# A change to a kernel

A Trainium2 kernel in Tile for eight cores. Each change is traced through the code before it is run; then its result is given, and at the end why.

## The inputs

From the reference program:

~~~python
D_MODEL = 1024
BATCH = 1
SEQ = 2048
DEPTH = 1
CTX_LEN = 256
GRID_W = 64
CHUNK = 64
N_DIR = 2
GLA_HEADS = 4
GLA_DK = 64
GLA_DV = 128
GLA_RANK = 16
GLA_TAU = 16.0
GLA_QK = GLA_HEADS * GLA_DK
GLA_V = GLA_HEADS * GLA_DV
GDN_HEADS = 4
GDN_DK = 128
GDN_DV = 128
GDN_QK = GDN_HEADS * GDN_DK
GDN_V = GDN_HEADS * GDN_DV
CONV_K = 3
CONV_CH = 2 * GDN_QK + GDN_V
EPS = 1e-6
SPLIT_SIZES = (GLA_QK, GLA_QK, GLA_V, GLA_V, N_DIR * GLA_RANK,
               GDN_QK, GDN_QK, GDN_V, GDN_V, N_DIR * GDN_HEADS, N_DIR * GDN_HEADS,
               2 * D_MODEL)
D_IN = sum(SPLIT_SIZES)
kernel_name = 'hybrid_gla_gdn_prefix_dit_block'
_drawn_inputs = setup_float32
def setup_float32(seed: int = 0) -> dict:
    key = jax.random.key(0)
    ks = jax.random.split(key, 24)
    def nrm(k, shape, scale):
        return jax.random.normal(k, shape, jnp.float32) * scale
    dt = jnp.exp(jax.random.uniform(ks[13], (DEPTH, N_DIR, GDN_HEADS), jnp.float32, np.log(1e-3), np.log(1e-1)))
    return {
        'x': nrm(ks[0], (BATCH, SEQ, D_MODEL), 1.0),
        'c': nrm(ks[1], (BATCH, D_MODEL), 1.0),
        'ctx': nrm(ks[2], (BATCH, CTX_LEN, D_MODEL), 1.0),
        'c_ctx': nrm(ks[3], (D_MODEL,), 1.0),
        'w_mod': nrm(ks[4], (DEPTH, D_MODEL, 3 * D_MODEL), 0.5 * D_MODEL ** -0.5),
        'b_mod': nrm(ks[5], (DEPTH, 3 * D_MODEL), 0.02),
        'norm_g': 1.0 + nrm(ks[6], (DEPTH, D_MODEL), 0.05),
        'w_in': nrm(ks[7], (DEPTH, D_MODEL, D_IN), D_MODEL ** -0.5),
        'gla_up': nrm(ks[8], (DEPTH, N_DIR, GLA_RANK, GLA_QK), GLA_RANK ** -0.5),
        'gla_ub': nrm(ks[9], (DEPTH, N_DIR, GLA_QK), 0.1),
        'gla_onorm': 1.0 + nrm(ks[10], (DEPTH, GLA_DV), 0.05),
        'gdn_conv': nrm(ks[11], (DEPTH, CONV_K, CONV_K, CONV_CH), 1.0 / CONV_K),
        'gdn_a_log': jnp.log(jax.random.uniform(ks[12], (DEPTH, N_DIR, GDN_HEADS), jnp.float32, 1.0, 16.0)),
        'gdn_dt_bias': dt + jnp.log(-jnp.expm1(-dt)),
        'gdn_onorm': 1.0 + nrm(ks[14], (DEPTH, GDN_DV), 0.05),
        'w_gla_out': nrm(ks[15], (DEPTH, GLA_V, D_MODEL), GLA_V ** -0.5),
        'w_gdn_out': nrm(ks[16], (DEPTH, GDN_V, D_MODEL), GDN_V ** -0.5),
        'b_gate': nrm(ks[17], (DEPTH, 2 * D_MODEL), 0.1),
        'w_o': nrm(ks[18], (DEPTH, D_MODEL, D_MODEL), D_MODEL ** -0.5),
        'final_g': 1.0 + nrm(ks[19], (D_MODEL,), 0.05),
    }
def setup_float32(seed=0):
    import zlib
    import numpy as np
    out = dict(_drawn_inputs(seed))
    spreads = {}
    factors = {'ctx': 8.0,
     'c_ctx': 8.0,
     'b_mod': 4.245,
     'norm_g': 4.161,
     'gla_up': 2.947,
     'gla_ub': 8.0,
     'gla_onorm': 8.0,
     'gdn_a_log': 3.315,
     'gdn_onorm': 8.0,
     'b_gate': 8.0}
    for name, (base, spread) in spreads.items():
        noise = np.random.default_rng([zlib.crc32(name.encode()), seed]).standard_normal(out[name].shape)
        drawn = base * np.exp(spread * noise) if base else spread * noise
        out[name] = __import__('jax').numpy.asarray(drawn.astype(out[name].dtype))
    for name, factor in factors.items():
        out[name] = (out[name] * factor).astype(out[name].dtype)
    return out
def setup_inputs():
    return {k: jnp.asarray(v).astype(jnp.bfloat16) for k, v in setup_float32(0).items()}
~~~

## The kernel

This version passes the check below. Parts that the changes do not touch are left out, as marked.

~~~python
import contextlib
import numpy as np
import ml_dtypes
from concourse import bass, mybir
from concourse.libnrt import (
    TRN2_NUM_CORES_PER_NODE as NODE,
    PhysicalAddress,
    get_dma_mask_from_physical,
    logical_to_physical_core_id,
)
from concourse.kernels.custom_comms.operand import DstId, remote_transfer
BF = mybir.dt.bfloat16
F32 = mybir.dt.float32
F16 = mybir.dt.float16
U16 = mybir.dt.uint16
A = mybir.ActivationFunctionType
OP = mybir.AluOpType
DBG = None
NCH = 18
EPS = 1e-6
def input_shard_spec():
    return {
        "w_mod": (None, None, ("core_a", "core_b", "hbm")),
        "x": (None, "hbm", None),
    }
def _consts():
# ... lines 27 to 55 left out
    for hs in (8, 4, 2, 1):
        u.append((s // (2 * hs) == t // (2 * hs)) & (s % (2 * hs) < hs) & (t % (2 * hs) >= hs))
    u.append(s == t)
    def pack(d, dt):
        off, parts, at = {}, [], 0
        for k, v in d.items():
            off[k] = (at, v.shape[1])
            at += v.shape[1]
            parts.append(np.asarray(v, np.float32))
        return np.concatenate(parts, 1).astype(dt), off
    cb, ob = pack(b, ml_dtypes.bfloat16)
    cf, of = pack(f, np.float32)
# ... lines 68 to 79 left out
def _peer(arm, rank):
    lg = arm.logical - arm.logical % 8 + rank
    return logical_to_physical_core_id(lg % NODE, arm.node_id_4 & 1, trn_type="TRN2")
def _engines(ps, pds):
    per = 16 // len(pds)
    free, out = 0xFFFF, {}
    for pd in sorted(pds, key=lambda p: bin(get_dma_mask_from_physical(ps, p)).count("1")):
        ok = get_dma_mask_from_physical(ps, pd) & free
        mine = [e for e in range(16) if ok >> e & 1][:per]
        assert len(mine) == per
        out[pd] = sum(1 << e for e in mine)
        free &= ~out[pd]
    return out
def kernel(tc, ins, outs):
    nc = tc.nc
    PE, DV, AC, PO, SY = nc.tensor, nc.vector, nc.scalar, nc.gpsimd, nc.sync
    G8 = [list(range(8))]
    pid = SY.partition_id()
    hd = pid // 2
# ... lines 99 to 102 left out
    def dbg(name, ap):
        if DBG is not None and name in DBG:
            d = nc.dram_tensor("dbg_" + name, list(ap.shape), ap.dtype)
            SY.dma_start(out=d[tuple(slice(None) for _ in ap.shape)], in_=ap)
    def send(c, targets, moves):
        for arm in tc.SwitchCoreId([mybir.EngineType.Pool], n=2 * NODE):
            r = arm.logical % 8
            peers = [_peer(arm, t) for t in targets(r)]
            eng = _engines(arm.pa.phys, peers)
            for sem, dst, src in moves:
                tr = []
                for pd in peers:
                    pa = PhysicalAddress.from_phys(pd)
                    tr.append(remote_transfer(dst_ids=[DstId(rid=pa.rid, pnc=pa.pnc)], dma_engine_mask=eng[pd],
                                              remote_sem=sem.sem, src=src, dst=dst(r)))
                c.remote_dma_fused(tr)
    cb, ob, cf, of, cu, dd = _consts()
    with contextlib.ExitStack() as st:
        sb = st.enter_context(tc.sbuf_pool(name="sb", bufs=1))
        tmp = st.enter_context(tc.sbuf_pool(name="tmp", bufs=2))
        mid = st.enter_context(tc.sbuf_pool(name="mid", bufs=1))
        mt = st.enter_context(tc.sbuf_pool(name="mt", bufs=2))
        ps = st.enter_context(tc.psum_pool(name="ps", bufs=2))
        flip = [0]
        BANKS = {"C": 2, "O": 1, "X": 2, "Y": 2, "L": 1}
        def bank(tag="S", dt=F32):
            if tag in "SF":
                flip[0] += 1
                tag = ("CYOCY" if tag == "S" else "YLYLY")[flip[0] % 5]
            nb = BANKS[tag]
            return ps.tile([128, 512 if dt == F32 else 1024], dt, name="b" + tag, tag=tag, bufs=nb)
        def order(ins, prev):
            tc.add_manual_dep(ins.ins, prev.ins.name,
                              mybir.DependencyInfo(mybir.DependencyClass.NoSync, mybir.DependencyReason.DATA), reason="act tables")
        era = {"set": 0, "load": None, "users": []}
        def act(out, in_, func, **kw):
            want = {A.Tanh: 0, A.Ln: 6}[func]
            if want != era["set"]:
                ld = AC.preload_act_table_set("natural_log_exp_and_others" if want else "exp_and_others")
                for u in era["users"] + ([era["load"]] if era["load"] is not None else []):
                    order(ld, u)
                era.update(set=want, load=ld, users=[])
            i = AC.activation(out, in_, func, **kw)
            if era["load"] is not None:
                order(i, era["load"])
            era["users"].append(i)
            return i
        bigs = contextlib.ExitStack()
        big = bigs.enter_context(tc.sbuf_pool(name="big", bufs=1, side="right"))
        p0s = contextlib.ExitStack()
        p0 = p0s.enter_context(tc.sbuf_pool(name="p0", bufs=1))
        vr0 = big.tile([16, 128], BF, name="vr0")
        vr1 = big.tile([32, 128], BF, name="vr1")
        vr2 = big.tile([46, 128], BF, name="vr2")
        wm = p0.tile([128, 8, 384], BF, name="wm")
        CB = sb.tile([128, cb.shape[1]], BF, name="CB")
        CF = sb.tile([128, cf.shape[1]], F32, name="CF")
        CU = sb.tile([128, cu.shape[1]], U16, name="CU")
        DD = sb.tile([128, 132], BF, name="DD")
        def K(n):
            a, w = ob[n]
            return CB[:, a:a + w]
        def KF(n):
            a, w = of[n]
            return CF[:, a:a + w]
# ... lines 168 to 171 left out
        xt = [big.tile([128, 1024], BF, name="xt%d" % i) for i in range(3)]
        dh = dr * hd
        def seg(b):
            at = hd * 64 + dr * (960 - 512 * b) - dh * 128 + 256 * b
            return nc.s_assert_within(at, 0, 960, skip_runtime_bounds_check_because="one of the 16 segments of the half")
# ... lines 177 to 183 left out
        WQ = big.tile([128, 8, 128], BF, name="WQ")
        WG = big.tile([128, 8, 48], BF, name="WG")
        W = big.tile([128, 4, 8, 128], BF, name="W")
        def wcols(off, n):
            return win[0, :, bass.ds(off, n)].rearrange("(k p) c -> p k c", p=128)
# ... lines 189 to 205 left out
        upr = big.tile([32, 64], BF, name="upr")
        SY.dma_start(out=upr[:], in_=ins["gla_up"][0, :, :, bass.ds(hd * 64, 64)].rearrange("n r k -> (n r) k"))
        hsc = sb.tile([128, 2], BF, name="hsc")
# ... lines 209 to 212 left out
        vT0 = sb.tile([128, 16], F32, name="vT0")
        vT1 = sb.tile([128, 32], F32, name="vT1")
        vT2 = sb.tile([128, 46], F32, name="vT2")
        def rowsT(vT, vr, n):
            pv = bank(dt=BF)
            PE.transpose(pv[:, 0:n], vr[0:n, :], K("I")[0:n, 0:n])
            DV.tensor_copy(vT[:], pv[:, 0:n])
        rowsT(vT0, vr0, 16)
        cs = sb.tile([128, 16], BF, name="cs")
        ct = sb.tile([128, 16], F32, name="ct")
# ... lines 223 to 230 left out
        m6 = sb.tile([128, 6], F32, name="m6")
        DV.tensor_copy(m6[:], pm[:, 0:6])
        ma = sb.tile([128, 8, 6], F32, name="ma")
        with tc.collective(replica_groups=G8, shared_outs=[ma[:]], sems=1) as c:
            inc = c.remote_dma_broadcast_einops(ma[:], m6[:], remote_sem=c.sems[0], repeat="R p f -> S p R f")
            c.wait_inc(c.sems[0], inc, acquire=[ma[:]])
        ss = sb.tile([128, 3], F32, name="ss")
        nhalf = sb.tile([128, 1], F32, name="nhalf")
        DV.memset(ss[:], 1.0)
        DV.memset(nhalf[:], -0.5)
        rs = sb.tile([128, 3], F32, name="rs")
        xs = []
        for i in (2, 0, 1):
            r = 128 if i < 2 else 64
            junk = p0.tile([128, 1024], BF, name="junk")
# ... lines 246 to 250 left out
        mod = sb.tile([128, 24, 2], F32, name="mod")
        DV.tensor_tensor(out=mod[:], in0=ma[:].rearrange("p r (j v) -> p (r j) v", v=2),
                         in1=vT1[:, 0:24].unsqueeze(2).to_broadcast([128, 24, 2]), op=OP.add)
        sc2 = sb.tile([128, 8, 2], F32, name="sc2")
        DV.scalar_tensor_tensor(out=sc2[:], in0=mod[:, 8:16, :], scalar=1.0,
                                in1=vT1[:, 24:32].unsqueeze(2).to_broadcast([128, 8, 2]), op0=OP.add, op1=OP.mult)
        hcr = big.tile([128, 4, 2, 8, 32], BF, name="hcr")
        hsO = big.tile([128, 2, 8, 128], BF, name="hsO")
        hsN = sb.tile([128, 8, 256], BF, name="hsN")
# ... lines 260 to 282 left out
        hT = big.tile([128, 2, 4, 8, 128], BF, name="hT")
        hC = big.tile([128, 8, 8, 32], BF, name="hC")
        with tc.collective(replica_groups=G8, shared_outs=[hT[:], hC[:]], sems=3) as c:
            inc = c.remote_dma_broadcast_einops(hC[:].rearrange("p r k t -> p r (k t)"),
                                                hcr[:].rearrange("p a d k t -> p (a d) (k t)"),
                                                remote_sem=c.sems[0], rearrange="R P S F -> S P R F")
            send(c, lambda r: [r % 2 + 2 * j for j in range(4)],
                 [(c.sems[1 + pc], lambda r, pc=pc: hT[:, pc, r // 2], hsO[:, pc]) for pc in (1, 0)])
            c.wait_inc(c.sems[0], inc, acquire=[hC[:]])
            for pc in (1, 0):
                c.wait_inc(c.sems[1 + pc], 16, acquire=[hT[:, pc]])
        dbg("hT", hT[:])
        dbg("hC", hC[:])
        p0s.close()
        gw = st.enter_context(tc.sbuf_pool(name="gw", bufs=1, reuse_waits="tile"))
        p1 = contextlib.ExitStack()
        p0b = p1.enter_context(tc.sbuf_pool(name="p0b", bufs=1, reuse_waits="tile"))
        rowsT(vT2, vr2, 46)
        dirs = sb.tile([128, 1], F32, name="dirs")
        DV.tensor_copy(dirs[:], DD[:, 131:132])
        wt = sb.tile([128, 3, 9], F32, name="wt")
        wr = sb.tile([128, 3, 9], F32, name="wr")
# ... lines 305 to 307 left out
        dg = p0b.tile([128, 3, 9, 128], BF, name="dg")
        for g in range(3):
            for t in range(9):
                DV.tensor_scalar(out=dg[:, g, t, :], in0=K("I"), scalar1=wt[:, g, t:t + 1], scalar2=None, op0=OP.mult)
        upd = sb.tile([32, 2, 64], BF, name="upd")
        drow = sb.tile([32, 1], F32, name="drow")
# ... lines 314 to 316 left out
        U = p0b.tile([128, 3, 18, 66], BF, name="U")
        UC = p0b.tile([128, 3, 258], BF, name="UC")
        RH = p0b.tile([128, 3, 64], BF, name="RH")
        HS = p0b.tile([128, 3, 64], BF, name="HS")
        SV = p0b.tile([128, 2, 1024], BF, name="SV")
        RSV = p0b.tile([128, 2, 1024], BF, name="RSV")
        SVP = sb.tile([128, 2, 1024], BF, name="SVP")
        RQK = p0b.tile([128, 4, 2, 128], BF, name="RQK")
        YP = p0b.tile([128, 3, 1024], BF, name="YP")
        vcx = p0b.tile([128, 2, 256], BF, name="vcx")
        QK = sb.tile([128, 9, 2, 128], BF, name="QK")
        Q2, K2 = QK[:, :, 0], QK[:, :, 1]
        vt = sb.tile([128, NCH, 128], BF, name="vt")
        zz = sb.tile([128, NCH, 2], F32, name="zz")
        Y = sb.tile([128, 3, NCH * 128], BF, name="Y")
        gm, ga = {}, {}
        def gate_tiles(part):
            gm[part] = mid.tile([128, 5, 128], F32, name="gm")
            ga[part] = mid.tile([128, 5, 128], F32, name="ga")
# ... lines 336 to 342 left out
        def hrhs(i, k):
            if i < 0:
                return hC[:, :, k, :]
            return hT[:, i, :, k, :].rearrange("p q (b t) -> p b q t", b=2)
        def pslot(p, i):
            if i < 0:
                return p[:, 0:256].rearrange("p (r t) -> p r t", r=8)
            return p[:].rearrange("p (b q t) -> p b q t", b=2, q=4)
        def gates_of(src, a0, part, tag="S"):
            n = src.shape[1]
            p = bank(tag)
            PE.matmul(p[:, 0:n], lhsT=upd[:].rearrange("p e c -> p (e c)"), rhs=src, start=True, stop=True)
            for e in range(2):
                sr = p[64 * e:64 * e + 64, 0:n].rearrange("p (a e t) -> p a e t", e=2, t=128)[:, :, e, :]
                ub = vT2[64 * e:64 * e + 64, 27:28]
                dsl = (slice(64 * e, 64 * e + 64), slice(a0, a0 + n // 256))
                DV.tensor_scalar(out=gm[part][dsl], in0=sr, scalar1=ub, scalar2=0.0, op0=OP.add, op1=OP.min)
                AC.activation(ga[part][dsl], sr, A.Abs, bias=ub)
        def tokens_of(vsrc, asrc, c0, n, tag="S"):
            pt = bank(tag, BF)
            for a in range(n):
                PE.transpose(pt[:, 128 * a:128 * a + 128], vsrc[:, 128 * a:128 * a + 128], K("I"))
            (AC.copy if c0 % 4 else DV.tensor_copy)(vt[:, c0:c0 + n, :], pt[:, 0:128 * n].rearrange("p (a t) -> p a t", t=128))
            pz = bank(tag)
            for a in range(n):
                PE.matmul(pz[:, 2 * a:2 * a + 2], lhsT=asrc[0:80, 128 * a:128 * a + 128], rhs=DD[0:80, 128:130], start=True, stop=True)
            DV.tensor_copy(zz[:, c0:c0 + n, :], pz[:, 0:2 * n].rearrange("p (c z) -> p c z", z=2))
        def project(i, w_, rows=128):
            p = bank()
            for k in range(8):
                PE.matmul(pslot(p[0:rows], i), lhsT=w_[:, k, :], rhs=hrhs(i, k), start=k == 0, stop=k == 7)
            return p
        def proj_qkv(i):
            for g in range(3):
                p = project(i, W[:, g])
                if i < 0:
                    (DV.tensor_copy if g % 2 else AC.copy)(UC[:, g, 1:257], p[:, 0:256])
                else:
                    eng = DV.tensor_copy if g % 2 else AC.copy
                    eng(U[:, g, 1 + 8 * i:9 + 8 * i, 1:65], p[:].rearrange("p (r c) -> p r c", c=64))
                    if i == 1:
                        DV.tensor_copy(HS[:, g, :], p[:, 448:512])
                yield 2.2 if i >= 0 else 1.1
# ... lines 386 to 405 left out
        TS = sb.tile([128, 13, NCH], F32, name="TS")
        R_Q, R_K, LB, GG, GM, CI, KB, KD, EG, VB, T0, T1, GL = range(13)
        def sumsq(c0, n, tag="S", engs=None):
            pss = bank(tag)
            for a in range(2):
                sq = tmp.tile([128, 512], BF, name="sq")
                y_ = Y[:, a, 128 * c0:128 * (c0 + n)]
                if a:
                    AC.activation(sq[:, 0:128 * n], y_, A.Square)
                else:
                    DV.tensor_tensor(out=sq[:, 0:128 * n], in0=y_, in1=y_, op=OP.mult)
                for ch in range(n):
                    PE.matmul(pss[:, a * n + ch:a * n + ch + 1], lhsT=sq[:, 128 * ch:128 * ch + 128],
                              rhs=K("ones")[:, 0:1], start=True, stop=True)
            DV.tensor_scalar(out=TS[:, 0:2, c0:c0 + n], in0=pss[:, 0:2 * n].rearrange("p (a c) -> p a c", a=2),
                             scalar1=4 * EPS, scalar2=None, op0=OP.add)
        def conv(i, sent=None):
            n = 256 if i < 0 else 512
            t0 = 0 if i < 0 else 256 + 512 * i
            for g in range(3):
                p = bank()
                if i < 0:
                    for t in range(3):
                        PE.matmul(p[:, 0:n], lhsT=dg[:, g, 3 + t, :], rhs=UC[:, g, t:t + 256], start=t == 0, stop=t == 2)
                else:
                    for t in range(9):
                        PE.matmul(p[:, 0:n].rearrange("p (r c) -> p r c", c=64), lhsT=dg[:, g, t, :],
                                  rhs=U[:, g, 8 * i + t // 3:8 * i + t // 3 + 8, t % 3:t % 3 + 64],
                                  start=t == 0, stop=t == 8)
                th = tmp.tile([128, 512], BF, name="th")
                act(th[:, 0:n], p[:, 0:n], A.Tanh, scale=0.5)
                DV.scalar_tensor_tensor(out=Y[:, g, t0:t0 + n], in0=th[:, 0:n], scalar=1.0, in1=p[:, 0:n],
                                        op0=OP.add, op1=OP.mult)
                if sent is not None:
                    sent(g)
                yield n / 200
        class Weave:
            def __init__(self):
                self.live, self.now, self.steps, self.count = [], 0.0, 0, 0
            def add(self, gen, late=0.0, rate=1.0):
                self.count += 1
                self.live.append([self.now + late, self.count, gen, rate])
            def run(self, until=lambda: False):
                while self.live and not until():
                    th = min(self.live)
                    self.steps += 1
                    assert self.steps < 30000, [x[2].__name__ for x in self.live]
                    self.now = max(self.now, th[0])
                    try:
                        th[0] += th[3] * next(th[2])
                    except StopIteration:
                        self.live.remove(th)
        W_ = Weave()
        flags = {}
        pair = lambda r: [r ^ 1]
        def need(*names):
            while not all(n in flags for n in names):
                yield 0.2
        def natural():
            for kh in range(2):
                pt = bank("L", BF)
                for k in range(4):
                    for i in range(2):
                        at_ = 256 * k + 128 * i
                        PE.transpose(pt[:, at_:at_ + 128], xt[i][:, 512 * kh + 128 * k:512 * kh + 128 * k + 128], K("I"))
                for k in range(4):
                    src, k_ = pt[:, 256 * k:256 * k + 256], 4 * kh + k
                    if k % 2:
                        flags["hsn"] = AC.activation(hsN[:, k_, :], src, A.Identity, scale=sc2[:, k_, 0:1], bias=mod[:, k_, 0:1])
                    else:
                        DV.tensor_scalar(out=hsN[:, k_, :], in0=src, scalar1=sc2[:, k_, 0:1], scalar2=mod[:, k_, 0:1], op0=OP.mult, op1=OP.add)
                yield 1.0
            flags["nat"] = True
        def front(c):
            gate_tiles(0)
            yield from proj_qkv(-1)
            yield from conv(-1)
            sumsq(0, 2)
            yield from proj_rest(-1)
            tokens_of(vcx[:, 0], vcx[:, 1], 0, 2)
            flags["ctx"] = True
            yield 0.5
            for i in (1, 0):
                yield from proj_rest(i)
                for a in range(2):
                    tokens_of(SV[:, 0, 512 * i + 256 * a:], SV[:, 1, 512 * i + 256 * a:], 2 + 4 * i + 2 * a, 2)
            flags["rest0"] = True
            yield from proj_qkv(1)
            passed = c.remote_sem_update_broadcast(c.sems[3]).ins
            send(c, pair, [(c.sems[0], lambda r: RH[:], HS[:]), (c.sems[1], lambda r: RSV[:], SV[:]), (c.sems[1], lambda r: RQK[:], QK[:, 1:5])])
            flags["qk"] = True
            yield from proj_qkv(0)
            c.wait_inc(c.sems[0], 16, acquire=[RH[:]])
            c.wait_inc(c.sems[3], passed.remote_sem_inc(), acquire=[RH[:]])
            PO.tensor_copy(U[:, :, 17, 1:65], RH[:, :, ::-1])
            yield from need("sz0", "sz2", "sk0", "gl0")
            for i in (1, 0):
                y_ = slice(512 * i, 512 * i + 512)
                yield from conv(i)
                if i:
                    c.wait_inc(c.sems[1], 32, acquire=[RSV[:], RQK[:]])
                    flags["rest"] = True
                send(c, pair, [(c.sems[2 if i else 4], lambda r, g=g: YP[:, g, y_], Y[:, g, 256 + 512 * i:768 + 512 * i]) for g in range(3)])
                flags["y%d" % i] = True
                sumsq(2 + 4 * i, 4)
                flags["own%d" % i] = True
                yield 1.0
        def partner_rest():
            yield from need("rest")
            yield 1.0
            PO.tensor_copy(SVP[:, 0], RSV[:, 0, ::-1])
            PO.tensor_copy(SVP[0:80, 1], RSV[0:80, 1, ::-1])
            for e in range(2):
                PO.tensor_copy(QK[64 * e:64 * e + 64, 5:9], RQK[64 - 64 * e:128 - 64 * e, ::-1, :, ::-1])
            yield 4.0
            for a in range(4):
                tokens_of(SVP[:, 0, 256 * a:], SVP[:, 1, 256 * a:], 10 + 2 * a, 2, tag="L")
                yield 1.0
            flags["prest"] = True
        def partner_y(c):
            for i in (1, 0):
                yield from need("y%d" % i)
                yield 5.0
                c.wait_inc(c.sems[2 if i else 4], 48, acquire=[YP[:, :, 512 * i:512 * i + 512]])
                c0 = 10 if i else 14
                for g in range(3):
                    PO.tensor_copy(Y[:, g, 128 * c0:128 * c0 + 512], YP[:, g, 512 * i:512 * i + 512][:, ::-1])
                yield 1.0
                sumsq(c0, 4, tag="Y")
                yield 1.0
            flags["partner"] = True
        hf = sb.tile([128, 2], F32, name="hf")
        DV.tensor_copy(hf[:], hsc[:])
        AC.activation(hf[:, 0:1], hf[:, 0:1], A.Exp)
        DV.tensor_scalar(out=hf[:, 0:1], in0=hf[:, 0:1], scalar1=-1.0, scalar2=None, op0=OP.mult)
        def scal_z(c0, n):
# ... lines 542 to 559 left out
            DV.tensor_scalar(out=t_[:, VB, :], in0=t_[:, VB, :], scalar1=0.5, scalar2=None, op0=OP.mult)
            flags["sz%d" % c0] = True
        def scal_k(c0, n):
            t_ = TS[:, :, c0:c0 + n]
            act(t_[:, 0:2, :], t_[:, 0:2, :], A.Ln)
            DV.tensor_scalar(out=t_[:, R_K, :], in0=t_[:, R_K, :], scalar1=-0.5, scalar2=None, op0=OP.mult)
            DV.tensor_scalar(out=t_[:, R_Q, :], in0=t_[:, R_Q, :], scalar1=-0.5, scalar2=-0.5 * float(np.log(128.0)), op0=OP.mult, op1=OP.add)
            DV.tensor_tensor(out=t_[:, CI, :], in0=t_[:, LB, :], in1=t_[:, R_K, :], op=OP.add)
            DV.tensor_tensor(out=t_[:, KB, :], in0=t_[:, CI, :], in1=t_[:, GM, :], op=OP.add)
            DV.tensor_tensor(out=t_[:, KD, :], in0=t_[:, GL, :], in1=t_[:, R_K, :], op=OP.add)
            AC.activation(t_[:, KB:KD + 1, :], t_[:, KB:KD + 1, :], A.Exp)
            flags["sk%d" % c0] = True
        rst = mid.tile([128, 5, 128], BF, name="rst")
        PO.memset(rst[:], 1.0)
        PO.memset(rst[:, :, 0:1], 0.0)
        QE = mid.tile([128, 9, 128], BF, name="QE")
        egl = mid.tile([128, 9, 2], F32, name="egl")
        kd2 = mid.tile([128, NCH, 2, 64], BF, name="kd2")
        att = mid.tile([128, NCH, 128], BF, name="att")
# ... lines 579 to 581 left out
        def gla(part):
# ... lines 583 to 587 left out
            ar = slice(a0, a0 + na)
            fl = lambda ap: ap.rearrange("p a b -> p (a b)")
            g_, a_ = gm[part][:, 0:na], ga[part][:, 0:na]
            q_, k_ = Q2[:, ar], K2[:, ar]
            AC.activation(a_, a_, A.Exp, scale=-1.0)
            act(a_, a_, A.Ln, bias=1.0)
            flags["gl%d" % part] = True
            DV.tensor_tensor(out=g_, in0=g_, in1=a_, op=OP.subtract)
            yield 2.2
            B = mid.tile([128, 5, 128], F32, name="B")[:, 0:na]
            DV.tensor_tensor_scan(out=fl(B), data0=fl(rst[:, 0:na]), data1=fl(g_), initial=0.0, op0=OP.mult, op1=OP.add)
            yield 1.5
            E = mt.tile([128, 5, 128], BF, name="E")[:, 0:na]
# ... lines 601 to 603 left out
            el = mid.tile([128, 5], F32, name="el")[:, 0:na]
# ... lines 605 to 608 left out
            D = mt.tile([128, 5, 128], F32, name="D", bufs=1)[:, 0:na]
            PO.tensor_tensor(out=D, in0=B[:, :, 127:128].to_broadcast([128, na, 128]), in1=B, op=OP.subtract)
            E = mt.tile([128, 5, 128], BF, name="E")[:, 0:na]
            AC.activation(E, D, A.Exp, scale=1.0 / 16)
            KDt = mt.tile([128, 5, 128], BF, name="Kl")[:, 0:na]
# ... lines 614 to 621 left out
            acc = mid.tile([128, 2, 5, 32], F32, name="acc")[:, :, 0:na]
            for li, hsz in enumerate((64, 32, 16, 8, 4, 2, 1, 0)):
                if hsz:
                    nb = 128 // (2 * hsz)
                    D = mt.tile([128, 5, 128], F32, name="D", bufs=1)[:, 0:na]
                    Ql = mt.tile([128, 5, 128], BF, name="Ql")[:, 0:na]
                    Kl = mt.tile([128, 5, 128], BF, name="Kl")[:, 0:na]
                    E = mt.tile([128, 5, 128], BF, name="E")[:, 0:na]
                    bl = lambda ap: ap.rearrange("p a (b u) -> p a b u", u=2 * hsz)
                    Bv, Dv, Ev, qv, kv = bl(B), bl(D), bl(E), bl(Ql), bl(Kl)
                    lo, hi = slice(0, hsz), slice(hsz, 2 * hsz)
# ... lines 633 to 673 left out
            done_gla[part] = True
            flags["gla%d" % part] = True
        sg_m = mid.tile([128, 128], F32, name="sg_m")
        sg = mid.tile([128, 128], BF, name="sg")
        sd_m = mid.tile([128, 128], F32, name="sd_m")
        sd = [mid.tile([128, 128], BF, name="sd%d" % i) for i in range(2)]
        for t_ in (sg_m, sg, sd_m, sd[0]):
            DV.memset(t_[:], 0.0)
        def bc(ap, n, w=128):
            return ap.unsqueeze(1).to_broadcast([128, n, w])
        def v4(t, n, w=128):
            return t[:, 0:n * w].rearrange("p (a t) -> p a t", t=w)
        def col(row, c0, n, w=128):
            return TS[:, row, c0:c0 + n].unsqueeze(2).to_broadcast([128, n, w])
        class Part:
            def __init__(self, nm, c0, n, tag, keep, tmp_):
                self.nm, self.c0, self.n, self.tag, self.tmp = nm, c0, n, tag, tmp_
                t = lambda k, pool=keep: pool.tile([128, n, 128], BF, name=k + nm)
                self.kd, self.vb, self.U, self.wT = t("kd"), t("vb"), t("U"), t("wT")
                if c0 >= 2:
                    self.aq, self.qg = t("aq"), t("qg")
                self.kbg, self.LT, self.L16, self.O16, self.O32, self.Ue = (t(k, tmp_) for k in ("kbg", "LT", "L16", "O16", "O32", "Ue"))
        def chunks(P, c0, n):
# ... lines 697 to 700 left out
            S = mt.tile([128, 4, 128], F16, name="S")
            IC = mt.tile([128, 4, 128], F16, name="IC")
            PO.tensor_tensor(out=IC[:, 0:n], in0=bc(K("I"), n), in1=col(CI, c0, n), op=OP.mult)
            (DV if c0 < 10 else PO).tensor_tensor(out=S[:, 0:n], in0=bc(K("strict"), n), in1=col(GG, c0, n), op=OP.mult)
            isx = c0 >= 2
            if isx:
                IQ = mt.tile([128, 4, 128], F16, name="IQ", bufs=1)
                GB = mt.tile([128, 4, 128], F16, name="GB", bufs=1)
                PO.tensor_tensor(out=IQ[:, 0:n], in0=bc(K("I"), n), in1=col(R_Q, c0, n), op=OP.mult)
# ... lines 710 to 718 left out
            Eb = mt.tile([128, 4, 128], BF, name="Eb")
# ... lines 720 to 722 left out
            LT = P.LT[:, o]
# ... lines 724 to 744 left out
            if isx:
# ... lines 746 to 750 left out
                E2 = mt.tile([128, 4, 128], BF, name="E2", bufs=1)
# ... lines 752 to 763 left out
                qe = mt.tile([128, 512], BF, name="qe", bufs=1)
# ... lines 765 to 768 left out
        def solve(P):
# ... lines 770 to 772 left out
            for it in range(15):
# ... lines 774 to 776 left out
                Tc = mt.tile([128, n, 16], BF, name="Tc" + nm)
# ... lines 778 to 780 left out
            def expand(Tx, w, mask, Ue):
                pt = bank(tag, BF)
                for hs in halves:
                    m = hs.stop - hs.start
                    DV.tensor_tensor(out=Te[:, hs].rearrange("p a (b w) -> p a b w", w=w),
                                     in0=Tx[:, hs].unsqueeze(2).to_broadcast([128, m, 128 // w, w]),
                                     in1=K(mask).rearrange("p (b w) -> p b w", w=w).unsqueeze(1).to_broadcast([128, m, 128 // w, w]), op=OP.mult)
                    for a in range(hs.start, hs.stop):
                        PE.transpose(pt[:, 128 * a:128 * a + 128], Te[:, a, :], K("I"))
                    AC.copy(Ue[:, hs].rearrange("p a t -> p (a t)"), pt[:, 128 * hs.start:128 * hs.stop])
                    yield 0.9
            for w, Of, hm, mask in ((16, P.O16, "h16", "b16"), (32, P.O32, "h32", "b32")):
                Tn = P.tmp.tile([128, n, 2 * w], BF, name="Tn%d" % w + nm)
# ... lines 794 to 797 left out
                Xc = P.tmp.tile([128, n, w], BF, name="Xc%d" % w + nm)
# ... lines 799 to 810 left out
            Xc = P.tmp.tile([128, n, 64], BF, name="Xc64" + nm)
# ... lines 812 to 825 left out
        def emit(po, ch, ty):
            b, half = (ch - 2) // 2, (ch - 2) % 2
            src = po[:, 0:128].rearrange("p (q t) -> p q t", q=2).unsqueeze(2)
            if b < 4:
                dst = ose[3 - b][:, 2 * half:2 * half + 2, bass.ds(drA, 1), ty, :]
            else:
                dst = ose[b - 4][:, 2 - 2 * half:4 - 2 * half, bass.ds(1 - drA, 1), ty, :]
                src = src[:, ::-1]
            AC.copy(dst, src)
        def gdn_step(ch, P):
# ... lines 836 to 840 left out
            vn = mt.tile([128, 128], BF, name="vn")
# ... lines 842 to 845 left out
                PE.matmul(pd[:, 0:128], lhsT=P.kd[:, a, :], rhs=vn[:], start=True, stop=True)
                DV.scalar_tensor_tensor(out=s1[:], in0=sd_m[:], scalar=TS[:, EG, ch:ch + 1], in1=pd[:, 0:128], op0=OP.mult, op1=OP.add)
                DV.scalar_tensor_tensor(out=sd_m[:], in0=sd_m[:], scalar=TS[:, EG, ch:ch + 1], in1=pd[:, 0:128], op0=OP.mult, op1=OP.add)
            if ch >= 2:
                po = bank("C")
                PE.matmul(po[:, 0:128], lhsT=s0[:], rhs=P.qg[:, a, :], start=True, stop=False)
                PE.matmul(po[:, 0:128], lhsT=vn[:], rhs=P.aq[:, a, :], start=False, stop=True)
                emit(po, ch, 1)
            yield 1.3
        def gla_step(ch):
            e = ch % 2
            hp = slice(64 * e, 64 * e + 64)
            if ch >= 2:
                po = bank("O")
                PE.matmul(po[:, 0:128], lhsT=sg[hp, :], rhs=QE[hp, ch // 2, :], start=True, stop=False)
                PE.matmul(po[:, 0:128], lhsT=vt[:, ch, :], rhs=att[:, ch, :], start=False, stop=True)
                emit(po, ch, 0)
                yield 0.3
            if ch < NCH - 1:
                pd = bank("O")
                PE.matmul(pd[:, 0:128], lhsT=kd2[:, ch, :, :].rearrange("p r d -> p (r d)"), rhs=vt[:, ch, :], start=True, stop=True)
                DV.scalar_tensor_tensor(out=sg_m[:], in0=sg_m[:], scalar=egl[:, ch // 2, e:e + 1], in1=pd[:, 0:128], op0=OP.mult, op1=OP.add)
                AC.copy(sg[:], sg_m[:])
            yield 1.6
        pre = {0: Part("c", 0, 2, "X", mid, mid)}
        pas, pbs = contextlib.ExitStack(), contextlib.ExitStack()
        at = {"d": -1, "g": -1}
        def chain_d():
            for i, (c0, n) in enumerate(((0, 2), (2, 8), (10, 4), (14, 4))):
                yield from need("ok%d" % i, "front")
                for a in range(n):
                    yield from gdn_step(c0 + a, pre[i])
                    at["d"] = c0 + a
        def chain_g():
            yield from need("front")
            for ch in range(NCH):
                while (ch >= 10) not in done_gla:
                    yield 0.2
                yield from gla_step(ch)
                at["g"] = ch
        def gla_all():
            yield from need("qk")
            yield from gla(0)
            yield from need("prest", "y0")
            yield from gla(1)
        def pre_own():
            yield from need("qk")
            scal_z(0, 2)
            scal_z(2, 8)
            scal_k(0, 2)
            yield 2.0
            yield from chunks(pre[0], 0, 2)
            yield from solve(pre[0])
            flags["ok0"] = True
        def pre_own2():
            yield from need("own0", "nat")
            scal_k(2, 8)
            yield 2.0
            bigs.close()
            keep = st.enter_context(tc.sbuf_pool(name="pa", bufs=1, side="right", reuse_waits="tile"))
            pre[1] = Part("a", 2, 8, "X", keep, pas.enter_context(tc.sbuf_pool(name="pat", bufs=1, side="right", reuse_waits="tile")))
            yield from chunks(pre[1], 6, 4)
            yield from chunks(pre[1], 2, 4)
            yield from solve(pre[1])
            flags["ok1"] = True
        def pre_partner():
            yield from need("prest", "own0")
            scal_z(10, 8)
            yield from need("partner", "front")
            scal_k(10, 8)
            yield 1.0
            yield from chunks(pre[2], 10, 4)
            yield from solve(pre[2])
            flags["ok2"] = True
        def pre_partner2():
            yield from need("sk10", "ok1")
            yield from chunks(pre[3], 14, 4)
            yield from solve(pre[3])
            flags["ok3"] = True
        gtb = sb.tile([128, 4, 8, 2, 64], BF, name="gtb")
        sg8 = sb.tile([128, 4, 8, 64], BF, name="sg8")
        epsb = sb.tile([128, 1], F32, name="epsb")
        DV.memset(epsb[:], EPS)
        hb = sb.tile([128, 18], F32, name="hb")
        DV.tensor_scalar(out=hb[:], in0=vT2[:, 28:46], scalar1=0.5, scalar2=None, op0=OP.mult)
        def gates():
            yield from natural()
            wgs = []
            def fetch(m, eng):
                col_ = 1024 + 128 * m if m < 4 else (3104 + 128 * (m - 4) if m < 8 else 3632 + 128 * (m - 8))
                wg = gw.tile([128, 8, 256], BF, name="wg", bufs=2)
                wgs.append(wg)
                return eng.dma_start(out=wg[:], in_=win[0, :, col_:col_ + 256].rearrange("(k p) c -> p k c", p=128))
            for m in (0, 2):
                order(fetch(m, AC), flags["hsn"])
            yield from need("sk10", "gl1")
            for m in range(0, 24, 2):
                for j in range(2):
                    yield 0.9
                    p = bank("L")
                    for k in range(8):
                        PE.matmul(p[:, 0:256], lhsT=wgs[m // 2][:, k, 128 * j:128 * j + 128], rhs=hsN[:, k, :], start=k == 0, stop=k == 7)
                    pb = p[:, 0:256].rearrange("p (b t) -> p b t", b=4)
                    if m < 8:
                        th = tmp.tile([128, 512], BF, name="th")
                        act(th[:, 0:256], p[:, 0:256], A.Tanh, scale=0.5)
                        DV.scalar_tensor_tensor(out=sg8[:, :, m + j, :], in0=th[:, 0:256].rearrange("p (b t) -> p b t", b=4), scalar=1.0, in1=pb, op0=OP.add, op1=OP.mult)
                    else:
                        act(gtb[:, :, (m + j - 8) % 8, (m - 8) // 8, :], pb, A.Tanh, scale=0.5, bias=hb[:, 2 + m + j - 8:3 + m + j - 8])
                if m + 4 < 24:
                    fetch(m + 4, SY)
            flags["gmm"] = True
        with tc.collective(replica_groups=G8, shared_outs=[RH[:], RSV[:], RQK[:], YP[:]], sems=5) as c:
            W_.add(front(c))
            W_.add(gla_all(), rate=1.4)
            W_.add(pre_own(), rate=1.3)
            W_.add(pre_own2(), rate=1.1)
            W_.add(pre_partner(), rate=1.15)
            W_.add(pre_partner2(), rate=1.15)
            W_.add(partner_rest())
            W_.add(partner_y(c))
            W_.add(chain_d())
            W_.add(chain_g())
            W_.add(gates(), rate=1.4)
            W_.run(lambda: "partner" in flags and "prest" in flags)
        flags["front"] = True
        p1.close()
        ph = st.enter_context(tc.sbuf_pool(name="ph", bufs=1, reuse_waits="tile"))
        pre[2] = Part("b", 10, 4, "Y", ph, ph)
        pre[3] = Part("e", 14, 4, "X", ph, ph)
        orv = [ph.tile([128, 4, 2, 2, 64], BF, name="orv%d" % e) for e in range(4)]
        ose = [ph.tile([128, 4, 2, 2, 64], BF, name="ose%d" % e) for e in range(4)]
        wo = ph.tile([128, 8, 1024], BF, name="wo")
        th8 = ph.tile([128, 1024], BF, name="th8")
        SY.dma_start(out=wo[:], in_=ins["w_o"][0].rearrange("(k p) c -> p k c", p=128))
        def gates_end():
            yield from need("gmm")
            for ty in range(2):
                s_ = sg8[:, :, 4 * ty:4 * ty + 4, :].rearrange("p b h t -> p b (h t)")
                DV.tensor_scalar(out=s_, in0=s_, scalar1=hb[:, ty:ty + 1], scalar2=None, op0=OP.mult)
            yield 1.0
            for i in range(2):
                pgt = bank("L")
                for k in range(4):
                    gx = tmp.tile([128, 128], BF, name="gx")
                    DV.tensor_scalar(out=gx[:], in0=K("ones"), scalar1=mod[:, 16 + 4 * i + k, 0:1], scalar2=0.5, op0=OP.mult, op1=OP.mult)
                    PE.matmul(pgt[:, 128 * k:128 * k + 128], lhsT=gx[:], rhs=K("I"), start=True, stop=True)
                DV.tensor_copy(th8[:, 512 * i:512 * i + 512], pgt[:])
                yield 1.0
            for k in range(8):
                DV.tensor_tensor(out=wo[:, k, :], in0=wo[:, k, :], in1=th8[:], op=OP.mult)
                yield 1.0
            flags["gates"] = True
        W_.add(gates_end())
        def swap(c, e, sem):
            inc = c.remote_dma_broadcast_einops(orv[e][:].rearrange("p h d y t -> p (h d) (y t)"),
                                                ose[e][:].rearrange("p h d y t -> p (h d) (y t)"),
                                                remote_sem=sem, rearrange="R P S F -> S P R F")
            c.wait_inc(sem, inc, acquire=[orv[e][:]])
        def finish(c, u, al):
            b0 = 2 - 2 * u
            os_ = mt.tile([128, 2, 4, 2, 64], BF, name="os", tag="E")
            osq = mt.tile([128, 2, 512], BF, name="osq", tag="Kl")
            for s_ in range(2):
                ov = orv[3 - b0 - s_][:].rearrange("p h d y t -> p d y h t")
                for y in range(2):
                    DV.tensor_tensor(out=os_[:, y, :, s_, :], in0=ov[:, 0, y], in1=ov[:, 1, y, :, ::-1], op=OP.add)
            yT = mt.tile([128, 8, 128], BF, name="yT", tag="Ql")
# ... lines 1014 to 1019 left out
                p = bank("F")
                PE.matmul(p[:], lhsT=K("ones"), rhs=osq[:, y], start=True, stop=True)
                act(p[:], p[:], A.Ln, scale=1.0 / 128, bias=epsb[:, 0:1])
                AC.activation(osq[:, y], p[:], A.Exp, scale=-0.5)
                DV.tensor_tensor(out=osq[:, y], in0=osf, in1=osq[:, y], op=OP.mult)
                DV.tensor_tensor(out=yT[:, 4 * y:4 * y + 4, :].rearrange("p m (s t) -> p m s t", s=2), in0=osq[:, y].rearrange("p (m s t) -> p m s t", s=2, t=64),
                                 in1=sg8[:, b0:b0 + 2, 4 * y:4 * y + 4, :].rearrange("p s m t -> p m s t"), op=OP.mult)
            yield 5.0
            mT = mt.tile([128, 8, 128], BF, name="mT", tag="D", bufs=1)
            for mh in range(4):
                p = bank("F")
                pv_ = p[:].rearrange("p (m y t) -> p m y t", m=2, y=2)
                for m in range(2):
                    mc = 128 * (2 * mh + m)
                    for ty, w_ in ((0, wga), (1, wgb)):
                        for k in range(4):
                            PE.matmul(pv_[:, m, ty, :], lhsT=w_[:, k, mc:mc + 128], rhs=yT[:, 4 * ty + k, :], start=k == 0, stop=k == 3)
                mm = mt.tile([128, 2, 2, 2, 64], BF, name="mm", tag="Eb")
                for s_ in range(2):
                    DV.scalar_tensor_tensor(out=mm[:, :, :, s_, :].rearrange("p m y t -> p (m y) t"), in0=gtb[:, b0 + s_, 2 * mh:2 * mh + 2].rearrange("p m y t -> p (m y) t"), scalar=1.0,
                                            in1=p[:].rearrange("p (a s t) -> p a s t", s=2, t=64)[:, :, s_, :], op0=OP.add, op1=OP.mult)
                mv = mm[:].rearrange("p m y s t -> p m y (s t)")
                DV.tensor_tensor(out=mT[:, 2 * mh:2 * mh + 2, :], in0=mv[:, :, 0], in1=mv[:, :, 1], op=OP.add)
                yield 1.5
            s2 = mt.tile([128, 4], F32, name="s2")
            pp = [bank("F"), bank("F")]
            for nh in range(2):
                cs_ = slice(512 * nh, 512 * nh + 512)
                PE.matmul(pp[nh][:], lhsT=K("I"), rhs=xr[u][:, cs_], start=True, stop=False)
                for k in range(8):
                    PE.matmul(pp[nh][:], lhsT=mT[:, k, :], rhs=wo[:, k, cs_], start=False, stop=k == 7)
                AC.activation(osq[:, nh], pp[nh][:], A.Square, accum_out=s2[:, nh:nh + 1])
                yield 2.2
            DV.tensor_tensor(out=s2[:, 2:3], in0=s2[:, 0:1], in1=s2[:, 1:2], op=OP.add)
            act(s2[:, 2:3], s2[:, 2:3], A.Ln, scale=1.0 / 1024, bias=epsb[:, 0:1])
            AC.activation(s2[:, 3:4], s2[:, 2:3], A.Exp, scale=-0.5)
            for nh in range(2):
                cs_ = slice(512 * nh, 512 * nh + 512)
                fin = mt.tile([128, 512], BF, name="fin", tag="IC")
                DV.scalar_tensor_tensor(out=fin[:], in0=pp[nh][:], scalar=s2[:, 3:4], in1=fg[:, cs_], op0=OP.mult, op1=OP.mult)
                for i, (col0, w_, a_) in enumerate(al):
                    if col0 // 512 != nh:
                        continue
                    sem = c.sems[2 + i]
                    inc = c.remote_dma_broadcast_einops(a_, fin[:, col0 - 512 * nh:col0 - 512 * nh + w_], remote_sem=sem, repeat="R p f -> S p R f")
                    c.wait_inc(sem, inc, acquire=[a_])
                    for s_ in range(2):
                        b = b0 + s_
                        o0 = outs[0][0, 256 * b:256 * b + 256, col0:col0 + w_].rearrange("(h p) c -> p h c", p=64)
                        o1 = outs[0][0, 256 * (7 - b):256 * (7 - b) + 256, col0:col0 + w_].rearrange("(h p) c -> p h c", p=64)
                        SY.dma_start(out=o0, in_=a_[64 * s_:64 * s_ + 64, 0::2, :])
                        SY.dma_start(out=o1, in_=a_[64 * s_:64 * s_ + 64, 7::-2, :])
        W_.run(lambda: "ok1" in flags)
        pas.close()
        pw_ = st.enter_context(tc.sbuf_pool(name="pw", bufs=1, side="right", reuse_waits="tile"))
        wga = pw_.tile([128, 4, 1024], BF, name="wga")
        wgb = pw_.tile([128, 4, 1024], BF, name="wgb")
        SY.dma_start(out=wga[:], in_=ins["w_gla_out"][0].rearrange("(k p) c -> p k c", p=128))
        SY.dma_start(out=wgb[:], in_=ins["w_gdn_out"][0].rearrange("(k p) c -> p k c", p=128))
        W_.run(lambda: "ok2" in flags and "gates" in flags and "gla1" in flags)
        fg = th8
        SY.dma_start(out=fg[:], in_=ins["final_g"][:].partition_broadcast(128))
        xr = []
        for u in range(2):
            xr.append(mid.tile([128, 1024], BF, name="xr%d" % u, tag=("gm", "ga")[u]))
            for s_ in range(2):
                SY.dma_start(out=xr[u][64 * s_:64 * s_ + 64, :], in_=ins["x"][0, bass.ds(seg(2 - 2 * u + s_), 64), :])
        def out_stream(c, u, al):
            yield from need("sw%d" % (2 * u), "sw%d" % (2 * u + 1))
            yield from finish(c, u, al)
            flags["fin%d" % u] = True
        def swaps(c, u):
            for i in range(2):
                e = 2 * u + i
                while min(at["d"], at["g"]) < 11 + 2 * e:
                    yield 0.2
                swap(c, e, c.sems[i])
                flags["sw%d" % e] = True
                yield 2.5
        al = [[(512 * i, 512, nc.dram_tensor("al%d" % i, [128, 8, 512], BF)[:, :, :]) for i in range(2)]]
        with tc.collective(replica_groups=G8, shared_outs=[t[:] for t in orv[0:2]] + [a[2] for a in al[0]], sems=4) as c:
            W_.add(swaps(c, 0))
            W_.add(out_stream(c, 0, al[0]))
            W_.run(lambda: "fin0" in flags and "ok3" in flags)
        al.append([(0, 512, Y[:].rearrange("p g t -> p (g t)")[:, 0:4096].rearrange("p (r f) -> p r f", r=8))]
                  + [(512 + 256 * i, 256, gw.tile([128, 8, 256], BF, name="al%d" % i, tag="wg", bufs=2)[:]) for i in range(2)])
        with tc.collective(replica_groups=G8, shared_outs=[t[:] for t in orv[2:4]] + [a[2] for a in al[1]], sems=5) as c:
            W_.add(swaps(c, 1))
            W_.add(out_stream(c, 1, al[1]))
            W_.run()
        dbg("att", att[:])
        dbg("TS", TS[:])
~~~

## The check

Each version is built for the chip and then run in the instruction-level simulator with its race detector on. The run must end, and the outputs must be finite and agree with the reference within bounds. A version can fail by a data race, a semaphore race, a deadlock, NaN or inf, wrong values, a read of memory that it has not written, or a refusal by the build. The simulator fills memory that was never written with NaN and refuses most reads of bytes that still belong to an earlier tile. Tile gives a tile its slot at its first write; tiles of one tag take their slots in the order in which the code first writes them, while other ready work may be reordered; a deadlock over slots is found when the kernel is built. The race detector takes semaphore waits and drains, with what follows from them, as order. Queue order serves between TensorE's matmuls and transposes, except in the row-tile case below; on another engine it does not order a compute instruction's write after an earlier compute instruction's read, whatever the distance. It also counts as data races, when nothing orders them, two engines on one PSUM bank and 32-partition quadrant, reads included; two matmuls from different row tiles of one tiling mode into one bank and quadrant; and two Pool instructions in which different Q7 cores both read or both write the same 16 partitions, the cores being counted from each operand's start partition. A wait on an engine's compute instruction covers its earlier compute instructions. Most reads of SBUF or PSUM bytes last written under another tensor's name are refused, padding included.

## Change 1, to the kernel above

~~~diff
--- before.py
+++ after.py
@@ -449,7 +449,7 @@
                 while self.live and not until():
                     th = min(self.live)
                     self.steps += 1
-                    assert self.steps < 30000, [x[2].__name__ for x in self.live]
+                    assert self.steps < 200000, [x[2].__name__ for x in self.live]
                     self.now = max(self.now, th[0])
                     try:
                         th[0] += th[3] * next(th[2])
@@ -886,7 +886,8 @@
         def gla_all():
             yield from need("qk")
             yield from gla(0)
-            yield from need("prest", "y0")
+        def gla_late():
+            yield from need("prest", "y0", "gla0")
             yield from gla(1)
         def pre_own():
             yield from need("qk")
@@ -958,14 +959,15 @@
         with tc.collective(replica_groups=G8, shared_outs=[RH[:], RSV[:], RQK[:], YP[:]], sems=5) as c:
             W_.add(front(c))
             W_.add(gla_all(), rate=1.4)
+            W_.add(gla_late(), rate=0.6)
             W_.add(pre_own(), rate=1.3)
-            W_.add(pre_own2(), rate=1.1)
-            W_.add(pre_partner(), rate=1.15)
-            W_.add(pre_partner2(), rate=1.15)
+            W_.add(pre_own2(), rate=0.25)
+            W_.add(pre_partner(), rate=0.5)
+            W_.add(pre_partner2(), rate=0.7)
             W_.add(partner_rest())
             W_.add(partner_y(c))
-            W_.add(chain_d())
-            W_.add(chain_g())
+            W_.add(chain_d(), rate=0.25)
+            W_.add(chain_g(), rate=0.25)
             W_.add(gates(), rate=1.4)
             W_.run(lambda: "partner" in flags and "prest" in flags)
         flags["front"] = True
@@ -1060,7 +1062,7 @@
                 for i, (col0, w_, a_) in enumerate(al):
                     if col0 // 512 != nh:
                         continue
-                    sem = c.sems[2 + i]
+                    sem = c.sems[4 + 2 * u + i]
                     inc = c.remote_dma_broadcast_einops(a_, fin[:, col0 - 512 * nh:col0 - 512 * nh + w_], remote_sem=sem, repeat="R p f -> S p R f")
                     c.wait_inc(sem, inc, acquire=[a_])
                     for s_ in range(2):
@@ -1088,23 +1090,18 @@
             yield from need("sw%d" % (2 * u), "sw%d" % (2 * u + 1))
             yield from finish(c, u, al)
             flags["fin%d" % u] = True
-        def swaps(c, u):
-            for i in range(2):
-                e = 2 * u + i
+        def swaps(c):
+            for e in range(4):
                 while min(at["d"], at["g"]) < 11 + 2 * e:
                     yield 0.2
-                swap(c, e, c.sems[i])
+                swap(c, e, c.sems[e])
                 flags["sw%d" % e] = True
                 yield 2.5
-        al = [[(512 * i, 512, nc.dram_tensor("al%d" % i, [128, 8, 512], BF)[:, :, :]) for i in range(2)]]
-        with tc.collective(replica_groups=G8, shared_outs=[t[:] for t in orv[0:2]] + [a[2] for a in al[0]], sems=4) as c:
-            W_.add(swaps(c, 0))
+        al = [[(512 * i, 512, nc.dram_tensor("al%d%d" % (u, i), [128, 8, 512], BF)[:, :, :]) for i in range(2 - u)] for u in range(2)]
+        al[1] += [(512 + 256 * i, 256, gw.tile([128, 8, 256], BF, name="al%d" % i, tag="wg", bufs=2)[:]) for i in range(2)]
+        with tc.collective(replica_groups=G8, shared_outs=[t[:] for t in orv] + [a[2] for b in al for a in b], sems=9) as c:
+            W_.add(swaps(c), rate=0.25)
             W_.add(out_stream(c, 0, al[0]))
-            W_.run(lambda: "fin0" in flags and "ok3" in flags)
-        al.append([(0, 512, Y[:].rearrange("p g t -> p (g t)")[:, 0:4096].rearrange("p (r f) -> p r f", r=8))]
-                  + [(512 + 256 * i, 256, gw.tile([128, 8, 256], BF, name="al%d" % i, tag="wg", bufs=2)[:]) for i in range(2)])
-        with tc.collective(replica_groups=G8, shared_outs=[t[:] for t in orv[2:4]] + [a[2] for a in al[1]], sems=5) as c:
-            W_.add(swaps(c, 1))
             W_.add(out_stream(c, 1, al[1]))
             W_.run()
         dbg("att", att[:])
~~~

### Trace

1. The hunks, in order.
 - Weave: the step limit goes from 30000 to 200000.
 - `gla_all` is split. `gla(1)` moves to `gla_late`, which needs `prest`, `y0`, `gla0`. Tiles: `gla`'s tags in `mid` and `mt`.
 - Rates: `gla_late` 0.6, `pre_own2` 0.25, `pre_partner` 0.5, `pre_partner2` 0.7, both chains 0.25. These alter the order of emission on all shared tags and banks.
 - `finish`: the semaphore becomes `c.sems[4 + 2 * u + i]`.
 - `swaps` covers e = 0..3 with `c.sems[e]`. `al` is built ahead: DRAM `al00`, `al01`, `al10`, and two `gw` tiles of tag `wg`. One collective with 9 semaphores replaces two, and the intermediate `W_.run(lambda: "fin0" in flags and "ok3" in flags)` goes away.

2. Step limit. A waiting generator yields 0.2, and at rate 0.25 advances only 0.05 per step, so more steps are spent. The limit is a Python assert and emits no instruction. The larger figure covers the spinning.

3. `gla_late`. Can `gla(1)` start before `gla(0)` ends? `need("prest", "y0", "gla0")` includes `flags["gla%d" % part] = True`, set at the end of `gla`. The two parts cannot overlap in code. `gates` waits on `gl1`, and nothing in `gla(1)` waits on `gates`.

4. Pool lifetimes under the new rates. `pre_own2` still waits for `own0` and `nat` before `bigs.close()`; by `own0` the front has emitted its projections, and by `nat` the reads of `xt` are emitted. `pre_partner` needs `front` before using `pre[2]`. `pre_partner2` needs `sk10`, which follows `front`, so `pre[3]` exists. `pas.close()` follows `ok1`. These places close by flags rather than by rates.

5. Semaphore indices. Swaps use 0, 1, 2, 3. For u = 0, i = 0, 1 gives 4, 5. For u = 1, i = 0, 1, 2 gives 6, 7, 8. Nine indices, each used by one broadcast and one wait; `sems=9` fits, and no two broadcasts share one.

6. `al`. For u = 0, `range(2)` gives columns 0 and 512, 512 wide. For u = 1, `range(1)` gives (0, 512), then (512, 256) and (768, 256). In `finish`, `col0 // 512 != nh` picks 0 for nh = 0 and 512, 768 for nh = 1; the slice of `fin` is 0:256 and 256:512. Shapes agree with `a_` as `[128, 8, w_]`. The `wg` tiles come after twelve fetches, and `gates` is in flags before the collective, so all readers of the earlier `wg` tiles are already emitted and none depends on the collective.

7. `swaps`. Is `ose[e]` complete when sent? `emit` writes `ose[3 - b]` for b < 4 and `ose[b - 4]` after. `ose[0]` gets b = 3 and b = 4, the last being ch 10, 11; the bound is 11 + 0. `ose[3]` ends with ch 16, 17; the bound is 17. `finish` for u = 0 reads `orv[1]`, `orv[0]` after `sw0`, `sw1`; for u = 1 it reads `orv[3]`, `orv[2]` after `sw2`, `sw3`. Data flow is right.

8. What did the removed `W_.run` hold? Earlier, `fin0` had to be in flags before `out_stream(c, 1, ...)` was added, so every instruction of `finish(0)` stood before any of `finish(1)`. Now both generators are live in one `W_.run()`. Can they interleave, and do their tags survive it?

9. Emission times. Before the collective, `W_.run(lambda: "ok2" in flags and "gates" in flags and "gla1" in flags)` must end. After `sk10` and `gl1`, `gates` yields 24 times 0.9 at rate 1.4, about 30; `gates_end` then adds 1 + 2 + 8 = 11. `pre_partner2` also starts at `sk10` (and `ok1`) at rate 0.7; its costs are partly left out in `chunks` and `solve`, but it has about 41 units to reach `ok3`. The chains at 0.25 cost about 0.48 per chunk each. If `ok3` is in by then, `at` is probably 17 when `swaps` is added at time t.

10. In that case swaps 0..3 are emitted at t, t + 0.63, t + 1.25, t + 1.88. `out_stream` 0 polls every 0.2 and starts about t0 = t + 0.8; `out_stream` 1 starts about t0 + 1.2. `finish` yields 5.0, then 1.5 per mh, then 2.2 per nh. `finish(0)`: mh at t0 + 5, 6.5, 8, 9.5, final matmuls at 11 and 13.2. `finish(1)`: mh at t0 + 6.2, 7.7, 9.2, 10.7. The loops alternate: mh0 of 0, mh0 of 1, mh1 of 0, mh1 of 1, mh2 of 0, and so on.

11. Tags held. `os_` (E), `osq` (Kl) and `yT` (Ql) have 2 slots, one per generator. `mT` is `tag="D", bufs=1`. `finish(0)` writes it first, so `finish(1)`'s `mT` gets no slot until the first `mT` is released, after its last reader: `PE.matmul(pp[nh][:], lhsT=mT[:, k, :], ...)` with nh = 1 in `finish(0)`.

12. `mm` has `tag="Eb"`, two slots from `mt`. Take the slots in code order.
 - mm of (0, mh0): slot 1, released once `mT[:, 2 * mh:2 * mh + 2, :]` of `finish(0)` is written.
 - mm of (1, mh0): one slot, held; its reader writes the second `mT`, which has no slot.
 - mm of (0, mh1): the other slot, released normally.
 - mm of (1, mh1): that slot, held for the same reason.
 - mm of (0, mh2): no slot is free.

13. Could the scheduler slip out by reordering? Other ready work may move, but tiles of one tag are first written in code order, so (0, mh2) cannot take its `Eb` slot ahead of (1, mh1). The first `mT` cannot be released, because its mh2 part needs that `mm`, and the final matmuls need all eight slices. The second `mT` needs that release, and the two held `mm` tiles need the second `mT`. This is a closed cycle over slots D and Eb. The left-out lines of `finish` precede the `yield 5.0`; the cycle uses printed lines only.

14. How wide is the window? (1, mh1) must precede (0, mh3), so the start offset must be below about 3. A larger offset still has `mT` overlap up to about 8, with the one-slot bank `L` in `FLYLYLY`-style rotation (`"YLYLY"`) as a further risk. If `ok3` arrives much later than `gates`, `sw3` comes after `finish(0)` has been emitted and the cycle vanishes; the omitted yields of `solve` decide that margin.

15. Remaining places: PSUM sharing, activation-table edges and the `Y` tile, no longer used as `al`, add no unordered access, since Tile tracks every named tile and the remote writes have their own waits.

16. Weighing: semaphore counts, shapes and data flow close. The removed barrier lets two `finish` bodies interleave on a one-slot `mT` and two-slot `mm`. With the rates given, the offset is likely about 1.2. The forecast is a slot deadlock found at the build; the main doubt is the cost hidden in `solve`.

Verdict before the run: it deadlocks (chance of passing: 27 in 100).

### Result

The version deadlocked.

~~~text
concourse.bass_interp.DeadlockException: Deadlock detected!
Tile mT_6535 (needed by I-6556, InstTensorTensor from kernel.py::1044) is waiting for a slot of tag 'D' of pool 'mt' (bufs=1); all of that tag's slots are held by mT_6513.
Tile mm_6616 (needed by I-6617, InstTensorScalarPtr from kernel.py::1041) is waiting for a slot of tag 'Eb' of pool 'mt' (bufs=2); all of that tag's slots are held by mm_6553, mm_6595.
Tile bL_6641 (needed by I-6642, InstMatmult from kernel.py::1038) is waiting for a slot of tag 'L' of pool 'ps' (bufs=1); all of that tag's slots are held by bL_6599.
Tile bY_6684 (needed by I-6686, InstMatmult from kernel.py::1050) is waiting for a slot of tag 'Y' of pool 'ps' (bufs=2); all of that tag's slots are held by bY_6620, bY_6662.
If the tiles on a line above must be live at the same time, raise bufs= for their tag or give some of them another tag.
Core 0, ins I-6618, InstTensorScalarPtr from kernel.py::1041 deadlocked waiting for instruction I-6617, InstTensorScalarPtr from kernel.py::1041 to start in instruction I-6618
Core 0, ins I-6619, InstTensorTensor from kernel.py::1044 deadlocked waiting for instruction I-6617, InstTensorScalarPtr from kernel.py::1041 to complete in instruction I-6619
Core 0, ins I-6619, InstTensorTensor from kernel.py::1044 deadlocked waiting for instruction I-6618, InstTensorScalarPtr from kernel.py::1041 to complete in instruction I-6619
Core 0, ins I-6638, InstTensorScalarPtr from kernel.py::1041 deadlocked waiting for instruction I-6617, InstTensorScalarPtr from kernel.py::1041 to start in instruction I-6638
Core 0, ins I-6643, InstMatmult from kernel.py::1038 deadlocked waiting for instruction I-6642, InstMatmult from kernel.py::1038 to start in instruction I-6643
Core 0, ins I-6644, InstMatmult 
~~~

## Trying a fix

Steps 8 and 11 to 13 found it: mT_6513 holds the only D slot, mT_6535 waits, and mm_6553 and mm_6595 hold both Eb slots against mm_6616. The message is cut. A repair must emit `finish(0)` whole before `finish(1)`; `out_stream` can do so within one collective.

~~~diff
--- before.py
+++ after.py
@@ -1088,5 +1088,5 @@
                 SY.dma_start(out=xr[u][64 * s_:64 * s_ + 64, :], in_=ins["x"][0, bass.ds(seg(2 - 2 * u + s_), 64), :])
         def out_stream(c, u, al):
-            yield from need("sw%d" % (2 * u), "sw%d" % (2 * u + 1))
+            yield from need("sw%d" % (2 * u), "sw%d" % (2 * u + 1), *(["fin0"] * u))
             yield from finish(c, u, al)
             flags["fin%d" % u] = True
~~~

For u = 1 the stream now also needs `fin0`, set after all of `finish(0)`, so the first `mT` has every reader in code before the second, and the same holds for `mm`, `bL` and `bY`. No tile or semaphore is added. Doubt remains over the merged collective's remote writes and the shared Eb, IC and PSUM slots, should `chunks` still run beside `finish(0)`; the earlier kernel allowed that overlap too. Chance of passing: 84 in 100.

The patched version passed the check.

The run confirms that the build completes and the check passes once `fin0` gates the second stream; the patched version was not run on a chip. The patch cures the fault. It gives up the interleaved emission of the two `finish` bodies, which the kernel before change 1 did not have either, and keeps the single collective and the looped `swaps`. The rates and the `gla_late` split were not tested alone. That a repair must emit `finish(0)` whole before `finish(1)` was too strict: giving the second `mT` a slot of its own, by `bufs=2` or another tag, would also open the printed cycle over D and Eb, if SBUF has the room. That was not run.

## Why change 1 failed

The deciding rule is the check's: tiles of one tag are first written in code order, and a tile waits while its tag's slots are held. The slot counts come from the code. Before change 1, `W_.run(lambda: "fin0" in flags and "ok3" in flags)` stood ahead of the second stream, so the whole of `finish(0)` was emitted first.

On a chip. The build stops while the instructions are being ordered, so no program exists and nothing reaches a chip.

The trace in hindsight. The forecast was right. Steps 8 and 11 to 13 decided it, and they hold: the removed run barrier, the one-slot `mT`, the two-slot `mm`.

False: step 14, "in `FLYLYLY`-style rotation". The code has `("CYOCY" if tag == "S" else "YLYLY")`, so tag F rotates over Y, L, Y, L, Y.

Three counts hold: 24 × 0.9 × 1.4 = 30.24 in step 9, 2.5 × 0.25 = 0.625 in step 10, and twelve fetches in step 6.

Step 9 guessed the cost hidden in `solve` and `chunks`, and steps 10 and 14 rest on it. The failing run settles that doubt, because the bodies did alternate. The L risk of step 14 is no separate fault shown by the runs: with the two bodies in turn, the patched version passed with the same banks.

To carry over. When a change lets the emission of generators that share pool tags interleave, as removing a run-until barrier can, interleave them by hand and check, per tag in code order, whether tiles held by one body wait for a slot of a tag whose slots are all held, and whether the other body can only release one of these by getting a slot that the first body holds.
